# A change to a kernel

A Trainium2 kernel in raw Bass. Each change is traced through the code before it is run; then its result is given, and at the end why.

## The inputs

From the reference program:

~~~python
D_MODEL = 1024
BATCH = 1
SEQ = 256
DEPTH = 4
N_MIXERS = 3
SB_HEADS = 16
SB_HEAD_DIM = D_MODEL // SB_HEADS
SB_BLOCK = 128
SSD_EXPAND = 2
SSD_D_INNER = SSD_EXPAND * D_MODEL
SSD_HEAD_DIM = 64
SSD_HEADS = SSD_D_INNER // SSD_HEAD_DIM
SSD_GROUPS = 8
SSD_HPG = SSD_HEADS // SSD_GROUPS
SSD_STATE = 128
SSD_CONV = 4
SSD_CHUNK = 128
SSD_CONV_DIM = SSD_D_INNER + 2 * SSD_GROUPS * SSD_STATE
SSD_IN_DIM = SSD_D_INNER + SSD_CONV_DIM + SSD_HEADS
SSD_NORM_GROUP = SSD_D_INNER // SSD_GROUPS
SC_WIDTH = 3
D_FF = 2816
RMS_EPS = 1e-6
N_SB_LAYERS = (DEPTH + 2) // 3
N_SSD_LAYERS = (DEPTH + 1) // 3
N_SC_LAYERS = DEPTH // 3
kernel_name = "hybrid_sb_ssd_shortconv_macaron"
_drawn_inputs = setup_inputs
def setup_inputs(seed: int = 0) -> dict:
    key = jax.random.key(seed)
    ks = jax.random.split(key, 24)
    f32 = jnp.float32
    def wn(k, shape, fan_in):
        return jax.random.normal(k, shape, f32) * (fan_in ** -0.5)
    def gain(k, shape):
        return 1.0 + 0.01 * jax.random.normal(k, shape, f32)
    dt0 = jnp.exp(jax.random.uniform(ks[14], (N_SSD_LAYERS, SSD_HEADS), f32)
                  * (np.log(0.1) - np.log(0.001)) + np.log(0.001))
    dt_bias = dt0 + jnp.log(-jnp.expm1(-dt0))
    return {
        "x": jax.random.normal(ks[0], (BATCH, SEQ, D_MODEL), f32),
        "ffn1_norm": gain(ks[1], (DEPTH, D_MODEL)),
        "ffn1_w_gu": wn(ks[2], (DEPTH, D_MODEL, 2 * D_FF), D_MODEL),
        "ffn1_w_down": wn(ks[3], (DEPTH, D_FF, D_MODEL), D_FF),
        "mix_norm": gain(ks[4], (DEPTH, D_MODEL)),
        "ffn2_norm": gain(ks[5], (DEPTH, D_MODEL)),
        "ffn2_w_gu": wn(ks[6], (DEPTH, D_MODEL, 2 * D_FF), D_MODEL),
        "ffn2_w_down": wn(ks[7], (DEPTH, D_FF, D_MODEL), D_FF),
        "sb_w_qkv": wn(ks[8], (N_SB_LAYERS, D_MODEL, 3 * D_MODEL), D_MODEL),
        "sb_w_o": wn(ks[9], (N_SB_LAYERS, D_MODEL, D_MODEL), D_MODEL),
        "ssd_w_in": wn(ks[10], (N_SSD_LAYERS, D_MODEL, SSD_IN_DIM), D_MODEL),
        "ssd_conv_w": wn(ks[11], (N_SSD_LAYERS, SSD_CONV, SSD_CONV_DIM), SSD_CONV),
        "ssd_conv_b": 0.01 * jax.random.normal(ks[12], (N_SSD_LAYERS, SSD_CONV_DIM), f32),
        "ssd_dt_bias": dt_bias,
        "ssd_a_log": jnp.log(jax.random.uniform(ks[15], (N_SSD_LAYERS, SSD_HEADS), f32, 1.0, 16.0)),
        "ssd_d": gain(ks[16], (N_SSD_LAYERS, SSD_HEADS)),
        "ssd_norm": gain(ks[17], (N_SSD_LAYERS, SSD_D_INNER)),
        "ssd_w_out": wn(ks[18], (N_SSD_LAYERS, SSD_D_INNER, D_MODEL), SSD_D_INNER),
        "sc_w_in": wn(ks[19], (N_SC_LAYERS, D_MODEL, 3 * D_MODEL), D_MODEL),
        "sc_conv_w": wn(ks[20], (N_SC_LAYERS, SC_WIDTH, D_MODEL), SC_WIDTH),
        "sc_w_out": wn(ks[21], (N_SC_LAYERS, D_MODEL, D_MODEL), D_MODEL),
        "final_norm": gain(ks[22], (D_MODEL,)),
    }
def setup_inputs(seed=0):
    import zlib
    import numpy as np
    out = dict(_drawn_inputs(seed))
    spreads = {}
    factors = {'ffn1_norm': 5.483,
     'mix_norm': 2.973,
     'ffn2_norm': 7.427,
     'ssd_conv_b': 26.811,
     'ssd_d': 64.0,
     'ssd_norm': 56.256,
     'final_norm': 31.819}
    for name, (base, spread) in spreads.items():
        noise = np.random.default_rng([zlib.crc32(name.encode()), seed]).standard_normal(out[name].shape)
        drawn = base * np.exp(spread * noise) if base else spread * noise
        out[name] = __import__('jax').numpy.asarray(drawn.astype(out[name].dtype))
    for name, factor in factors.items():
        out[name] = (out[name] * factor).astype(out[name].dtype)
    return out
~~~

## The kernel

This version passes the check below. Parts that the changes do not touch are left out, as marked.

~~~python
from contextlib import ExitStack
import concourse.bass as bass
from concourse import mybir
F32 = mybir.dt.float32
F32R = mybir.dt.float32r
ACT = mybir.ActivationFunctionType
ALU = mybir.AluOpType
P = 128
SEQ, D, DFF = 256, 1024, 2816
HALVES = SEQ // P
KD = D // P
NB = D // 512
QUARTERS = NB * HALVES
# ... lines 14 to 28 left out
PHASES = [("ffn", 0, 0), ("attention", 0, 0), ("ffn", 0, 1),
          ("ffn", 1, 0), ("ssd", 1, 0), ("ffn", 1, 1),
          ("ffn", 2, 0), ("conv", 2, 0), ("ffn", 2, 1),
          ("ffn", 3, 0), ("attention", 3, 1), ("ffn", 3, 1)]
BLOCKS = {"ffn": 3 * GROUPS, "attention": 4 + 8 + 4, "ssd": 1 + 8 + 16 + 8, "conv": 16 + 4}
def at(value, step=None, per_step=0):
    return value if step is None else step * per_step + value
def build_trunk(nc, x, ffn1_norm, ffn1_w_gu, ffn1_w_down, mix_norm, ffn2_norm, ffn2_w_gu,
# ... lines 37 to 40 left out
    for kind, _, _ in PHASES:
# ... lines 42 to 44 left out
    n_phases = len(PHASES)
    def nth(kind, p):
        return sum(1 for k, _, _ in PHASES[:p] if k == kind)
    def before(p, **per_phase):
        return sum(per_phase.get(k, 0) for k, _, _ in PHASES[:p])
    def rows_before(p):
        return before(p, ffn=1, attention=1, conv=1)
    def raw_base(p):
        return before(p, ssd=3 * SSD_G, conv=2 * KD)
    def chan_base(p):
        return before(p, ssd=4 * SSD_G, conv=KD)
    def tap_base(p):
        return before(p, ssd=3 * 4 * SSD_G, conv=SC_W * KD)
# ... lines 58 to 60 left out
        return before(p, conv=KD)
    def mt_base(p):
        return before(p, attention=4, ssd=SSD_G, conv=KD)
    def mtp_base(p):
        return before(p, attention=4, ssd=SSD_G)
# ... lines 66 to 70 left out
    def out_blocks(kind):
        return {"attention": (12, 2), "ssd": (25, 4), "conv": (16, 2)}[kind]
    def rows(w, r0, nr, c0, nc_):
        return w[r0:r0 + nr * P, c0:c0 + nc_].rearrange("(k p) c -> p k c", p=P)
    def mixer_block(kind, index, i):
        if kind == "attention":
# ... lines 77 to 84 left out
            kh, n = divmod(i - 12, NB)
            return [(0, 512, 4, 512, rows(wo, 512 * kh, 4, 512 * n, 512))]
        if kind == "ssd":
# ... lines 88 to 99 left out
            kq, n = divmod(i - 25, NB)
# ... lines 101 to 106 left out
        kh, n = divmod(i - 16, NB)
        return [(0, 512, 4, 512, rows(wout, 512 * kh, 4, 512 * n, 512))]
    def block_columns(n):
        p = max(q for q in range(n_phases) if base[q] <= n)
        kind, i = PHASES[p][0], n - base[p]
        if kind == "ssd" and i == 0:
# ... lines 113 to 115 left out
    for p, (kind, _, index) in enumerate(PHASES):
# ... lines 117 to 129 left out
    with ctx:
# ... lines 131 to 133 left out
        def sem(name):
            return ctx.enter_context(nc.semaphore(name))
# ... lines 136 to 138 left out
        x_res = sb("x_res", [P, HALVES, D])
# ... lines 140 to 148 left out
        ident = sb("ident", [P, P])
# ... lines 150 to 157 left out
        rstd = sb("rstd", [P, 2])
        half_rstd = sb("half_rstd", [P, 2])
        rstd_diag = sb("rstd_diag", [P, HALVES, P])
# ... lines 161 to 172 left out
        xn = area(HALVES * D).rearrange("p (h c) -> p h c", h=HALVES)
# ... lines 174 to 178 left out
        v_sb = area(HALVES * D, True).rearrange("p (h c) -> p h c", h=HALVES)
# ... lines 180 to 191 left out
        z_sb = area(HALVES * SSD_INNER).rearrange("p (h c) -> p h c", h=HALVES)
# ... lines 193 to 204 left out
        bu = area(2 * SEQ).rearrange("p (b t) -> p b t", b=2)
        rstd_squared = area(SEQ)
        dt_bias_bc = sb("dt_bias_bc", [P, SSD_HEADS])
        a_log_bc = sb("a_log_bc", [P, SSD_HEADS])
        d_bc = sb("d_bc", [P, SSD_HEADS])
        dts = sb("dts", [P, 9, CH])
        acum = sb("acum", [P, CH])
        e_off = sb("e_off", [P, SSD_HEADS])
        to_end = sb("to_end", [P, SSD_HEADS])
        yss = sb("yss", [P, 2])
        yms = sb("yms", [P, 4])
        yrstd = sb("yrstd", [P, 2])
        bank = [ctx.enter_context(nc.psum_tensor(f"bank{i}", [P, 512], F32)) for i in range(8)]
        up = bank[4:6]
        tb = bank[6:8]
        def acc(i):
            return bank[i]
        stage_in = [sem(f"stage_in{i}") for i in range(STAGE_SLOTS)]
        hi_done = sem("hi_done")
        lo_done = sem("lo_done")
        block_used = sem("block_used")
        x_in = sem("x_in")
        norms_in = sem("norms_in")
        par_in = sem("par_in")
        bc_in = sem("bc_in")
        gain_in = sem("gain_in")
        out_done = sem("out_done")
        const_zero = sem("const_zero")
        const_done = sem("const_done")
        par_ps = sem("par_ps")
        par_sb = sem("par_sb")
        acc_ready = sem("acc_ready")
        x_updated = sem("x_updated")
        sq_done = sem("sq_done")
# ... lines 239 to 244 stand in the diff
        xt_ps = sem("xt_ps")
        xg_done = sem("xg_done")
        xt_hi_done = sem("xt_hi_done")
        xt_lo_done = sem("xt_lo_done")
        gate_normed = sem("gate_normed")
        silu_done = sem("silu_done")
        gated = sem("gated")
        ht_hi_done = sem("ht_hi_done")
        ht_lo_done = sem("ht_lo_done")
        mt_ps = sem("mt_ps")
        mt_src = sem("mt_src")
        mt_hi_done = sem("mt_hi_done")
        mt_lo_done = sem("mt_lo_done")
        squared_done = sem("squared_done")
        u_normed = sem("u_normed")
        xd_done = sem("xd_done")
        z_silu = sem("z_silu")
        v_ps, v_done = sem("v_ps"), sem("v_done")
# ... lines 263 to 283 left out
        def acc_wait(eng, p, i):
            kind = PHASES[p][0]
            if i == 3:
                eng.wait_ge(block_used, base[p + 1])
            elif kind == "ffn":
                eng.wait_ge(acc_ready, before(p, ffn=3, attention=2, ssd=2, conv=2) + i + 1)
            elif i == 1:
                eng.wait_ge(block_used, base[p + 1] - 1)
            else:
                eng.wait_ge(acc_ready, before(p, ffn=3, attention=2, ssd=2, conv=2) + i // 2 + 1)
        def gains(p):
            kind, layer, which = PHASES[p]
            first = 4 * KD if kind != "ffn" else gain_of[("ffn", which)]
            return first + KD * layer
        TAPS = N_NORM
        YNORM = N_NORM + N_TAP
        CBIAS = YNORM + SSD_INNER // P
        SCTAPS = CBIAS + SSD_CONV_DIM // P
        @block.sync
        def _(sp):
            def load_x(n):
                cols = slice(512 * n, 512 * (n + 1))
                sp.dma_start(x_res[:, :, cols], x[0].rearrange("(h p) c -> p h c", p=P)[:, :, cols]).then_inc(x_in, 16)
            def load_norms():
                for r0, src in ((0, ffn1_norm), (32, mix_norm), (64, ffn2_norm)):
                    sp.dma_start(par_rows[r0:r0 + 32, 0, :], src.rearrange("l (k c) -> (l k) c", c=P)).then_inc(norms_in, 16)
            def load_mixer_vectors():
                sp.dma_start(par_rows[0:N_TAP, 1, :], ssd_conv_w[0].rearrange("w (k c) -> (w k) c", c=P)).then_inc(par_in, 16)
                sp.dma_start(par_rows[0:16, 2, :], ssd_norm.rearrange("l (k c) -> (l k) c", c=P)).then_inc(par_in, 16)
                sp.dma_start(par_rows[16:48, 2, :], ssd_conv_b.rearrange("l (k c) -> (l k) c", c=P)).then_inc(par_in, 16)
                sp.dma_start(par_rows[48:72, 2, :], sc_conv_w[0].rearrange("w (k c) -> (w k) c", c=P)).then_inc(par_in, 16)
            def free_slot(n, step=None):
                if n >= STAGE_SLOTS:
                    sp.wait_ge(lo_done, at(n - STAGE_SLOTS + 1, step, LOOP_BLOCKS))
            def ffn_cols(g, step):
                return FFN_W * g if step is None else step * (2 * FFN_W) + FFN_W * g
            def load_gate_up(p, g, kh, n, step=None):
                free_slot(n, step)
                _, layer, which = PHASES[p]
                w = (ffn1_w_gu, ffn2_w_gu)[which][layer, 512 * kh:512 * (kh + 1), :].rearrange("(k p) c -> p k c", p=P)
                dst = stage[n % STAGE_SLOTS][:, :].rearrange("p (k c) -> p k c", k=4)
                for part in range(2):
                    c0 = ffn_cols(g, step) + DFF * part
                    sp.dma_start(dst[:, :, FFN_W * part:FFN_W * (part + 1)],
                                 w[:, :, bass.ds(c0, FFN_W)]).then_inc(stage_in[n % STAGE_SLOTS], 16)
            def load_down(p, g, n, step=None):
                free_slot(n, step)
                _, layer, which = PHASES[p]
                w = (ffn1_w_down, ffn2_w_down)[which][layer]
                for j in range(2):
                    r0 = ffn_cols(g, step) + P * j
                    sp.dma_start(stage[n % STAGE_SLOTS][:, D * j:D * (j + 1)],
                                 w[bass.ds(r0, P), :]).then_inc(stage_in[n % STAGE_SLOTS], 16)
            def load_group(p, g, step=None):
                load_gate_up(p, g, 0, blk_a(p, g), step)
# ... lines 339 to 347 stand in the diff
            for p, (kind, layer, index) in enumerate(PHASES):
                if kind == "ffn":
                    for g in range(0 if p > 0 else 1, LOOP_FROM):
                        load_group(p, g)
                    with sp.Fori(0, (LOOP_TO - LOOP_FROM) // 2) as step:
                        for g in (LOOP_FROM, LOOP_FROM + 1):
                            load_group(p, g, step)
                    load_group(p, GROUPS - 1)
                    load_down(p, GROUPS - 1, blk_d(p, GROUPS - 1))
                else:
                    for i in range(BLOCKS[kind]):
                        n = base[p] + i
                        free_slot(n)
                        for c0, cols, k, width, src in mixer_block(kind, index, i):
                            dst = stage[n % STAGE_SLOTS][:, 0:k * width].rearrange("p (k c) -> p k c", k=k)
                            sp.dma_start(dst[:, :, c0:c0 + cols], src).then_inc(stage_in[n % STAGE_SLOTS], 16)
            sp.dma_start(final_gain, final_norm.rearrange("(a d) -> a d", a=1).to_broadcast([P, D])).then_inc(gain_in, 16)
            for h in range(HALVES):
                sp.wait_ge(xn_done, h + 1)
                sp.dma_start(out[0, h * P:(h + 1) * P, :], xn[:, h, :]).then_inc(out_done, 16)
            sp.wait_ge(out_done, 16 * HALVES)
        @block.gpsimd
        def _(pool):
            pool.memset(ident[:, :], 0.0).then_inc(const_zero, 1)
            pool.wait_ge(const_zero, 1)
            pool.affine_select(out=ident[:, :], in_=ident[:, :], compare_op=ALU.not_equal, fill=1.0,
# ... lines 374 to 381 left out
            pool.wait_ge(const_zero, 8)
            pool.affine_select(out=upper[:, :], in_=upper[:, :], compare_op=ALU.is_ge, fill=0.0,
                               base=0, pattern=[[1, P]], channel_multiplier=-1).then_inc(const_done, 1)
            pool.affine_select(out=neg_lower[:, :], in_=neg_lower[:, :], compare_op=ALU.is_ge, fill=0.0,
                               base=0, pattern=[[-1, P]], channel_multiplier=1).then_inc(const_done, 1)
            pool.affine_select(out=keep[:, :], in_=keep[:, :], compare_op=ALU.is_gt, fill=0.0,
                               base=0, pattern=[[1, P]], channel_multiplier=-1).then_inc(const_done, 1)
            pool.affine_select(out=bar[:, :], in_=bar[:, :], compare_op=ALU.is_gt, fill=-1e30,
                               base=0, pattern=[[1, P]], channel_multiplier=-1).then_inc(const_done, 1)
            pool.dma_start(dt_bias_bc[:, :], ssd_dt_bias.to_broadcast([P, SSD_HEADS])).then_inc(bc_in, 16)
            pool.dma_start(a_log_bc[:, :], ssd_a_log.to_broadcast([P, SSD_HEADS])).then_inc(bc_in, 16)
            pool.dma_start(d_bc[:, :], ssd_d.to_broadcast([P, SSD_HEADS])).then_inc(bc_in, 16)
            def root(mean, t, result, step_sem, first, done, scale):
                pool.tensor_scalar(t[:, 2:4], mean, scale, EPS, ALU.mult, ALU.add).then_inc(step_sem, 1)
                pool.wait_ge(step_sem, first)
                pool.tensor_tensor(result, t[:, 2:4], neg_half[:, :], ALU.pow).then_inc(done, 1)
            def phase_rstd(p):
                pool.wait_ge(sq_done, QUARTERS * (p + 1))
# ... lines 400 to 406 stand in the diff
                    elif p >= 1:
                        pool.wait_ge(row_ps, rows_before(p))
                    for h in range(HALVES):
                        pool.tensor_scalar(rstd_diag[:, h, :], ident[:, :], rstd[:, h:h + 1], None,
                                           ALU.mult).then_inc(diag_done, 1)
                    pool.tensor_scalar(half_rstd[:, :], rstd[:, :], 0.5, None, ALU.mult).then_inc(diag_done, 1)
            for p in range(n_phases + 1):
                phase_rstd(p)
                if p < n_phases and PHASES[p][0] == "ssd":
                    def y_root(g):
                        pool.wait_ge(y_act, 2 * (g + 1))
                        root(yss[:, :], yms, yrstd[:, :], y_pool, g + 1, y_rstd, 1.0 / (SSD_INNER // SSD_G))
                    for g in range(SSD_G):
                        if g >= 1:
                            y_root(g - 1)
                        pool.wait_ge(tok_dve, 2 * g + 1)
                        pool.wait_ge(decay_done, 2 * g + 2)
                        for c in range(2):
                            d = decay[:, g, c, :, :]
                            pool.tensor_tensor(d, d, cb[:, c:c + 1, :].to_broadcast([P, SSD_HPG, P]),
                                               ALU.mult).then_inc(wdec_done, 1)
                    y_root(SSD_G - 1)
        @block.scalar
        def _(act):
            def split(n, step=None):
                if n >= total:
                    return
                s, q, c = n % STAGE_SLOTS, n % SPLIT_SLOTS, block_columns(n)
                act.wait_ge(stage_in[s], at(loaded[n], step, 2 * LOOP_BLOCKS // STAGE_SLOTS * 16))
                if n >= SPLIT_SLOTS:
                    act.wait_ge(block_used, at(n - SPLIT_SLOTS + 1, step, LOOP_BLOCKS))
                act.activation(w_hi[q][:, 0:c], stage[s][:, 0:c], ACT.Copy).then_inc(hi_done, 1)
            def entry(p):
                kind = PHASES[p][0] if p < n_phases else None
                def square(i):
                    h, n = i % 2, i // 2
                    if p == 0:
                        act.wait_ge(x_in, 16 * (n + 1))
                    else:
                        act.wait_ge(x_updated, QUARTERS * (p - 1) + i + 1)
                    act.activation(squares[:, i, :], x_res[:, h, 512 * n:512 * (n + 1)], ACT.Square,
                                   accum_out=ss[:, i:i + 1]).then_inc(sq_done, 1)
                def x_hi(i):
                    h, n = i % 2, i // 2
                    act.wait_ge(xg_done, QUARTERS * p + i + 1)
                    act.activation(xt_hi[:, 4 * n:4 * (n + 1), h * P:(h + 1) * P],
                                   xg[:, i, :].rearrange("p (k t) -> p k t", k=4),
                                   ACT.Copy).then_inc(xt_hi_done, 1)
                if kind is None or kind == "ssd":
# ... lines 456 to 461 stand in the diff
                if p == 0:
                    x_hi(0)
                    x_hi(1)
                    split(1)
                square(0)
                square(1)
                if p > 0:
                    x_hi(0)
                    x_hi(1)
                square(2)
                x_hi(2)
                square(3)
                x_hi(3)
            def rstd_row_copy(p):
                act.wait_ge(row_ps, rows_before(p) + 1)
                act.activation(rstd_row[:, :], tb[1][:, 0:SEQ], ACT.Copy).then_inc(row_done, 1)
            def ffn(p):
                f = nth("ffn", p)
# ... lines 480 to 482 left out
                def hidden_hi(g, step=None):
                    act.wait_ge(gated, at(GROUPS * f + g + 1, step, 2))
                    act.activation(hidden_pair(g)[0], hid.rearrange("p (j t) -> p j t", j=2),
                                   ACT.Copy).then_inc(ht_hi_done, 1)
                def group(g, step=None):
# ... lines 488 to 490 left out
                    if g == 0 and p == 0:
                        act.wait_ge(par_ps, 2)
                        act.activation(par[:, N_NORM:], tb[0][:, 0:N_TAP + N_REST], ACT.Copy).then_inc(par_sb, 1)
# ... lines 494 to 509 left out
            def attention(p):
                a = nth("attention", p)
# ... lines 512 to 518 left out
                for n in range(NB):
                    for h in range(HALVES):
                        if h == 0:
                            act.wait_ge(v_ps, NB * a + n + 1)
                        else:
                            act.wait_ge(block_used, b0 + 2 * n + 2)
                        act.activation(v_sb[:, h, 512 * n:512 * (n + 1)], bank[4 + 2 * n + h][:, :],
                                       ACT.Copy, scale=rstd[:, h:h + 1]).then_inc(v_done, 1)
# ... lines 527 to 531 left out
                def o_copy(j):
                    act.wait_ge(o_ps, 4 * a + j + 1)
                    act.activation(o_sb[:, :, :], tb[1][:, :].rearrange("p (h c) -> p h c", h=2),
                                   ACT.Copy).then_inc(o_done, 1)
                def o_hi(j):
                    act.wait_ge(mt_ps, mtp_base(p) + j + 1)
                    act.activation(mt_hi[:, 2 * j:2 * j + 2, :], tb[0][:, :].rearrange("p (j t) -> p j t", j=2),
                                   ACT.Copy).then_inc(mt_hi_done, 1)
                for j in range(4):
                    split(b0 + 8 + 2 * j)
                    for m in range(HEADS_PER_J):
                        h = HEADS_PER_J * j + m
                        H = HEADS * a + h
                        act.wait_ge(z_ps, H + 1)
                        act.activation(z_abs[:, h % 2, :], up[h % 2][:, 0:384], ACT.Abs).then_inc(abs_done, 1)
                        act.wait_ge(abs_done, H + 1)
                        act.activation(z_exp[:, h % 2, :], z_abs[:, h % 2, :], ACT.Exp, scale=-1.0).then_inc(exp_done, 1)
                        act.wait_ge(exp_done, H + 1)
# ... lines 550 to 556 stand in the diff
                        if j >= 1 and m == 3:
                            o_hi(j - 1)
# ... lines 559 to 565 stand in the diff
                split(b0 + 2)
                act.add_instruction(mybir.InstLoadActFuncSet(
                    act_func_set_id=LOG_EXP_SET, name=nc.get_next_instruction_name(),
                    engine=mybir.EngineType.Activation))
                def small_vectors():
                    act.wait_ge(cum2_ps, 1)
                    act.activation(acum[:, :], tb[1][:, 0:CH], ACT.Copy).then_inc(dt_act, 1)
                    act.wait_ge(dt_act, 5)
                    act.activation(e_off[:, :], acum[:, SSD_HEADS:CH], ACT.Exp).then_inc(dt_act, 1)
                    act.wait_ge(dt_dve, 10)
                    act.activation(to_end[:, :], dts[:, 7, 0:SSD_HEADS], ACT.Exp).then_inc(dt_act, 1)
                act.wait_ge(dt_dve, 1)
                act.activation(dts[:, 1, :], dts[:, 0, :], ACT.Abs).then_inc(dt_act, 1)
                act.wait_ge(dt_act, 1)
                act.activation(dts[:, 2, :], dts[:, 1, :], ACT.Exp, scale=-1.0).then_inc(dt_act, 1)
                act.wait_ge(dt_act, 2)
                act.activation(dts[:, 3, :], dts[:, 2, :], ACT.Ln, bias=1.0).then_inc(dt_act, 1)
                act.wait_ge(bc_in, 48)
                act.activation(dts[:, 8, 0:SSD_HEADS], a_log_bc[:, :], ACT.Exp).then_inc(dt_act, 1)
                split(b0 + 3)
                def z_copy(n):
                    for h in range(HALVES):
# ... lines 588 to 591 left out
                        act.activation(z_sb[:, h, 512 * n:512 * (n + 1)], up[h][:, :], ACT.Copy).then_inc(zz_done, 1)
# ... lines 593 to 606 left out
                def conv_first(g, c):
# ... lines 608 to 615 left out
                    act.activation(chan[:, c, :], bank[c][:, 0:SEQ], ACT.Identity,
                                   bias=par[:, CBIAS + k:CBIAS + k + 1], scale=par[:, t:t + 1]).then_inc(tap_first, 1)
# ... lines 618 to 625 left out
                def y_squares(g):
                    act.wait_ge(y_step, 5 * (g + 1))
                    for h in range(HALVES):
                        act.activation(y_sq[:, h, :], y_sb[:, h, :], ACT.Square,
                                       accum_out=yss[:, h:h + 1]).then_inc(y_act, 1)
                def y_scale(g):
                    act.wait_ge(y_rstd, g + 1)
                    for h in range(HALVES):
                        act.activation(y_sb[:, h, :], y_sb[:, h, :], ACT.Copy, scale=yrstd[:, h:h + 1])\
                           .then_inc(y_done, 1)
                def y_hi(g):
                    act.wait_ge(mt_ps, mtp_base(p) + g + 1)
                    for c in range(2):
                        k = YNORM + 2 * g + c
                        last = act.activation(mt_hi[:, 2 * g + c, :], up[0][:, c * SEQ:(c + 1) * SEQ], ACT.Copy,
                                              scale=par[:, k:k + 1])
# ... lines 642 to 644 left out
                for g in range(SSD_G):
# ... lines 646 to 650 left out
                    act.activation(b_tok, tb[1][:, 256:384], ACT.Copy).then_inc(tok_act, 1)
# ... lines 652 to 657 left out
                    act.activation(h_prev, up[1][:, 0:256], ACT.Copy).then_inc(hp_done, 1)
# ... lines 659 to 671 left out
            def conv_mixer(p):
# ... lines 673 to 675 left out
                def bu_hi(j):
                    act.wait_ge(mt_src, src_base(p) + j + 1)
                    act.activation(mt_hi[:, j, :], bu[:, j % 2, :], ACT.Copy).then_inc(mt_hi_done, 1)
                for j in range(KD):
# ... lines 680 to 685 left out
                    act.activation(u_sb[:, b, :], ch[:, b, :], ACT.Copy, scale=par[:, t:t + 1]).then_inc(tap_first, 1)
# ... lines 687 to 693 left out
            act.activation(par[:, 0:N_NORM], tb[0][:, 0:N_NORM], ACT.Copy).then_inc(par_sb, 1)
            split(0)
            for p, (kind, _, _) in enumerate(PHASES):
                entry(p)
                {"ffn": ffn, "attention": attention, "ssd": ssd, "conv": conv_mixer}[kind](p)
            entry(n_phases)
        @block.vector
        def _(dve):
            def split(n, step=None):
                if n >= total:
                    return
                s, q, c = n % STAGE_SLOTS, n % SPLIT_SLOTS, block_columns(n)
                dve.wait_ge(hi_done, at(n + 1, step, LOOP_BLOCKS))
                dve.tensor_tensor(w_lo[q][:, 0:c], stage[s][:, 0:c], w_hi[q][:, 0:c].bitcast(F32),
                                  ALU.subtract).then_inc(lo_done, 1)
            def by_column(columns, rest):
                return columns.unsqueeze(2).to_broadcast([P, columns.shape[1], rest])
            def update(p, i):
                kind = PHASES[p][0]
                h, n = i % 2, i // 2
# ... lines 714 to 720 stand in the diff
                kind = PHASES[p][0] if p < n_phases else None
                def upd(i):
                    if p >= 1:
                        update(p - 1, i)
                def gain(i):
                    n = i // 2
                    dve.wait_ge(xt_ps, QUARTERS * p + i + 1)
                    dve.tensor_tensor(xg[:, i, :].rearrange("p (k t) -> p k t", k=4),
                                      tb[i % 2][:, :].rearrange("p (k t) -> p k t", k=4),
                                      by_column(par[:, gains(p) + 4 * n:gains(p) + 4 * (n + 1)], P),
                                      ALU.mult).then_inc(xg_done, 1)
                def lo(i):
                    h, n = i % 2, i // 2
                    dve.wait_ge(xt_hi_done, QUARTERS * p + i + 1)
                    t = (slice(None), slice(4 * n, 4 * (n + 1)), slice(h * P, (h + 1) * P))
                    dve.tensor_tensor(xt_lo[t], xg[:, i, :].rearrange("p (k t) -> p k t", k=4),
                                      xt_hi[t].bitcast(F32), ALU.subtract).then_inc(xt_lo_done, 1)
                if kind is not None:
                    upd(0)
                    upd(1)
                    if kind == "ssd":
# ... lines 742 to 744 left out
                    if kind != "ssd":
# ... lines 746 to 750 left out
                    if kind != "ssd":
# ... lines 752 to 754 left out
                    if kind != "ssd":
# ... lines 756 to 759 left out
                    if kind == "ssd":
# ... lines 761 to 764 left out
                dve.wait_ge(rstd_done, p + 1)
                dve.wait_ge(gain_in, 16)
                for h in range(HALVES):
                    dve.scalar_tensor_tensor(xn[:, h, :], x_res[:, h, :], rstd[:, h:h + 1], final_gain,
                                             ALU.mult, ALU.mult).then_inc(xn_done, 1)
            def ffn(p):
                f = nth("ffn", p)
                def gate_rstd(g, step=None):
                    dve.wait_ge(block_used, at(blk_b(p, g) + 1, step, LOOP_BLOCKS))
                    if g == 0:
                        dve.wait_ge(row_done, rows_before(p) + 1)
# ... lines 776 to 805 left out
            def attention(p):
                a, b0 = nth("attention", p), base[p]
# ... lines 808 to 827 left out
                    dve.tensor_tensor(mt_lo[:, 2 * j:2 * j + 2, :], tb[0][:, :].rearrange("p (j t) -> p j t", j=2),
                                      mt_hi[:, 2 * j:2 * j + 2, :].bitcast(F32), ALU.subtract).then_inc(mt_lo_done, 1)
                dve.wait_ge(row_done, rows_before(p) + 1)
                for c in range(4):
                    qk_scale(0, c)
                for j in range(4):
                    split(b0 + 8 + 2 * j)
                    for m in range(HEADS_PER_J):
                        h = HEADS_PER_J * j + m
                        H = HEADS * a + h
                        if h >= 1:
                            weigh(h - 1)
                        dve.wait_ge(ln_done, H + 1)
                        dve.scalar_tensor_tensor(softplus[:, h % 2, :], up[h % 2][:, 0:384], 0.0,
                                                 z_ln[:, h % 2, :], ALU.max, ALU.add).then_inc(sp_step, 1)
                        dve.wait_ge(sp_step, HEADS * 2 * a + 2 * h + 1)
                        diag = softplus[:, h % 2, :].rearrange("p (b c) -> p b c", b=3)[:, 0:3:2, :]
                        dve.tensor_tensor(diag, diag, keep[:, :].unsqueeze(1).to_broadcast([P, 2, P]),
# ... lines 846 to 858 stand in the diff
                dve.wait_ge(semaphore, value)
            def ssd(p):
                b0 = base[p]
                split(b0 + 2)
                row = lambda k: dts[:, k, :]
                both = lambda v: v.unsqueeze(1).to_broadcast([P, 2, SSD_HEADS])
                pair = lambda v: v.rearrange("p (c h) -> p c h", c=2)
                dve.wait_ge(block_used, b0 + 1)
                dve.wait_ge(bc_in, 48)
                dve.tensor_tensor(pair(row(0)), pair(bank[0][:, 0:CH]), both(dt_bias_bc[:, :]), ALU.add).then_inc(dt_dve, 1)
                dve.wait_ge(dt_act, 3)
                chain(dt_dve, 2, dve.tensor_scalar(row(4), row(2), 1.0, None, ALU.add))
                chain(dt_dve, 3, dve.tensor_scalar(row(5), row(4), 1.0, None, ALU.subtract))
                chain(dt_dve, 4, dve.tensor_tensor(row(1), row(2), row(5), ALU.subtract))
                chain(dt_dve, 5, dve.reciprocal(row(2), row(4)))
                chain(dt_dve, 6, dve.tensor_tensor(row(5), row(1), row(2), ALU.mult))
                chain(dt_dve, 7, dve.scalar_tensor_tensor(row(4), row(0), 0.0, row(3), ALU.max, ALU.add))
                chain(dt_dve, 8, dve.tensor_tensor(row(6), row(4), row(5), ALU.add))
# ... lines 877 to 930 left out
                for g in range(SSD_G):
# ... lines 932 to 937 left out
                    for h in range(HALVES):
# ... lines 939 to 965 left out
            def conv_mixer(p):
# ... lines 967 to 972 left out
                for j in range(KD):
# ... lines 974 to 976 left out
                    if j == 0:
                        dve.wait_ge(row_done, rows_before(p) + 1)
# ... lines 979 to 992 left out
                    dve.wait_ge(u_normed, nth("conv", p) * KD + j + 1)
# ... lines 994 to 1001 left out
            for p, (kind, _, _) in enumerate(PHASES):
# ... lines 1003 to 1005 left out
                {"ffn": ffn, "attention": attention, "ssd": ssd, "conv": conv_mixer}[kind](p)
            entry(n_phases)
        @block.tensor
        def _(pe):
# ... lines 1010 to 1012 left out
            def x_stationary(out_, x_, w, passes, start, stop):
                for a, b in passes:
                    mm = pe.matmul(out_, x_[a], w[b], start=start and (a, b) == (0, 0), stop=stop and (a, b) == (1, 0))
                return mm
            def w_stationary(out_, x_, w, passes, start, stop):
                for a, b in passes:
                    mm = pe.matmul(out_, w[b], x_[a], start=start and (a, b) == (0, 0), stop=stop and (a, b) == (1, 0),
                                   skip_group_check=True)
                return mm
            def block_in(n, step=None):
                pe.wait_ge(lo_done, at(n + 1, step, LOOP_BLOCKS))
            def w_pair(n, c0, cols):
                q = n % SPLIT_SLOTS
                return w_hi[q][:, c0:c0 + cols], w_lo[q][:, c0:c0 + cols]
            def x_pair(k, t0=0, tokens=SEQ):
                return xt_hi[:, k, t0:t0 + tokens], xt_lo[:, k, t0:t0 + tokens]
            def transpose_entry(p, i):
                if p >= n_phases:
                    return
                h, n = i % 2, i // 2
                if p == 0:
                    pe.wait_ge(x_in, 16 * (n + 1))
                else:
                    pe.wait_ge(x_updated, QUARTERS * (p - 1) + i + 1)
# ... lines 1037 to 1043 stand in the diff
                    if PHASES[p][0] == "ssd":
                        mm = pe.matmul(out_, xk, rstd_diag[:, h, :], start=True, stop=True)
                    else:
                        mm = pe.transpose(out_, xk, ident[:, :])
                mm.then_inc(xt_ps, 1)
            def entry_early(p, i):
                if p < n_phases and PHASES[p][0] != "ssd" and i >= 1:
                    transpose_entry(p, i - 1)
            def entry_rest(p):
                if p == 0 or PHASES[p][0] == "ssd":
                    for i in range(QUARTERS - 1):
                        transpose_entry(p, i)
                if PHASES[p][0] == "ssd":
                    entry_last(p)
            def entry_last(p):
                transpose_entry(p, QUARTERS - 1)
# ... lines 1060 to 1066 stand in the diff
                mm.then_inc(row_ps, 1)
            def ffn(p):
                f = nth("ffn", p)
                def gate_up(g, kh, step=None):
                    n = (blk_a, blk_b)[kh](p, g)
                    block_in(n, step)
                    if g == 0:
                        pe.wait_ge(xt_hi_done, QUARTERS * p + 2 * kh + 2)
                    elif g == 1 and kh == 0:
                        pe.wait_ge(par_sb, 2)
                        pe.wait_ge(row_done, rows_before(p) + 1)
                    elif kh == 0:
                        pe.wait_ge(gated, at(GROUPS * f + g - 1, step, 2))
                    for passes in parts_of(g == 0):
                        if passes == PASSES[2:]:
                            pe.wait_ge(xt_lo_done, QUARTERS * p + 2 * kh + 2)
                        for c in range(4):
# ... lines 1084 to 1124 left out
            def out_part(p, kq, nb, h, ks=range(4)):
                kind = PHASES[p][0]
                first, nk = out_blocks(kind)
                n, i = base[p] + first + NB * kq + nb, 2 * nb + h
# ... lines 1129 to 1143 left out
            def out_projection(p, from_kq=0):
                for kq in range(from_kq, out_blocks(PHASES[p][0])[1]):
                    for nb in range(NB):
                        for h in range(HALVES):
# ... lines 1148 to 1154 left out
            def attention(p):
                a, b0 = nth("attention", p), base[p]
                for nb in range(NB):
                    for kh in range(2):
# ... lines 1159 to 1162 left out
                        else:
                            pe.wait_ge(row_done, rows_before(p) + 1)
                        for passes in parts_of(nb == 0):
                            if passes == PASSES[2:]:
                                pe.wait_ge(xt_lo_done, QUARTERS * p + 2 * kh + 2)
                            for h in range(HALVES):
# ... lines 1169 to 1224 left out
                def o_transpose(j):
# ... lines 1226 to 1228 left out
                    for c in range(2):
                        for h in range(HALVES):
                            mm = pe.transpose(tb[0][:, c * SEQ + h * P:c * SEQ + (h + 1) * P],
                                              o_sb[:, h, c * P:(c + 1) * P], ident[:, :])
# ... lines 1233 to 1262 left out
            def ssd(p):
                b0 = base[p]
                block_in(b0)
                for h in range(HALVES):
# ... lines 1267 to 1284 left out
                for nb in range(4):
                    for kh in range(2):
                        n = b0 + 1 + 2 * nb + kh
                        block_in(n)
                        for h in range(HALVES):
# ... lines 1290 to 1318 left out
                def x_to_tokens(g):
# ... lines 1320 to 1324 left out
                    for h in range(HALVES):
                        for c in range(2):
                            mm = pe.transpose(tb[0][:, 256 * h + P * c:256 * h + P * (c + 1)],
                                              chan[:, c, h * P:(h + 1) * P], ident[:, :])
                    mm.then_inc(tok_ps, 1)
                def scores(g):
# ... lines 1331 to 1334 left out
                    pe.transpose(tb[1][:, 256:384], chan[:, 2, 0:P], ident[:, :]).then_inc(tok_ps, 1)
# ... lines 1336 to 1352 left out
                def carried(g):
                    pe.wait_ge(hp_done, g + 1)
                    pe.matmul(up[1][:, 256:512], chan[:, 3, P:SEQ], h_prev, start=True, stop=True)
                def y_transpose(g):
                    pe.wait_ge(y_done, 2 * (g + 1))
                    for c in range(2):
                        for h in range(HALVES):
                            mm = pe.transpose(up[0][:, c * SEQ + h * P:c * SEQ + (h + 1) * P],
                                              y_sb[:, h, c * P:(c + 1) * P], ident[:, :])
                    mm.then_inc(mt_ps, 1)
                for s in range(8):
                    xbc_slice(0, s)
                for g in range(SSD_G):
                    def stream(slices):
                        for s in slices:
                            if g + 1 < SSD_G:
                                xbc_slice(g + 1, s)
                            elif s % 2 == 0:
# ... lines 1371 to 1379 stand in the diff
                    if g >= 1:
                        y_transpose(g - 1)
                    stream((6,))
                    carried(g)
                    stream((7,))
                    diagonal(g)
                for nb in range(NB):
                    for h in range(HALVES):
                        out_part(p, 1, nb, h)
                y_transpose(SSD_G - 1)
                out_projection(p, 2)
            def conv_mixer(p):
                b0 = base[p]
                for j in range(KD):
                    if j == 1:
                        pe.wait_ge(row_done, rows_before(p) + 1)
                    if j >= 2:
                        pe.wait_ge(mt_src, src_base(p) + j - 1)
# ... lines 1398 to 1416 left out
            def to_channels(rows_, c0):
                for r, n_rows, c in rows_:
                    mm = pe.transpose(tb[0][:, c - c0:c - c0 + n_rows], par_rows[0:n_rows, r, :],
                                      ident[0:n_rows, 0:n_rows])
# ... lines 1421 to 1428 left out
            for p, (kind, _, _) in enumerate(PHASES):
                entry_rest(p)
                {"ffn": ffn, "attention": attention, "ssd": ssd, "conv": conv_mixer}[kind](p)
# ... lines 1432 to 1448 left out
~~~

## The check

Each version is built for the chip and then run in the instruction-level simulator with its race detector on. The run must end, and the outputs must be finite and agree with the reference within bounds. A version can fail by a data race, a semaphore race, a deadlock, NaN or inf, wrong values, a read of memory that it has not written, or a refusal by the build. The simulator fills memory that was never written with NaN and refuses most reads of bytes that still belong to an earlier tile. The race detector takes semaphore waits and drains, with what follows from them, as order. Queue order serves between TensorE's matmuls and transposes, except in the row-tile case below; on another engine it does not order a compute instruction's write after an earlier compute instruction's read, whatever the distance. It also counts as data races, when nothing orders them, two engines on one PSUM bank and 32-partition quadrant, reads included; two matmuls from different row tiles of one tiling mode into one bank and quadrant; and two Pool instructions in which different Q7 cores both read or both write the same 16 partitions, the cores being counted from each operand's start partition. A wait on an engine's compute instruction covers its earlier compute instructions. Most reads of SBUF or PSUM bytes last written under another tensor's name are refused, padding included.

## Change 1, to the kernel above

~~~diff
--- before.py
+++ after.py
@@ -239,6 +239,7 @@
         rms_step = sem("rms_step")
         rstd_done = sem("rstd_done")
         diag_done = sem("diag_done")
+        ssd_diag = sem("ssd_diag")
         row_ps = sem("row_ps")
         row_done = sem("row_done")
         xn_done = sem("xn_done")
@@ -339,9 +340,9 @@
                 load_gate_up(p, g, 1, blk_b(p, g), step)
                 if g >= 1:
                     load_down(p, g - 1, blk_d(p, g - 1), step)
-            load_x(0)
             load_norms()
             load_gate_up(0, 0, 0, blk_a(0, 0))
+            load_x(0)
             load_x(1)
             load_gate_up(0, 0, 1, blk_b(0, 0))
             load_mixer_vectors()
@@ -400,7 +401,7 @@
                 pool.tensor_tensor(ms[:, 0:2], ss[:, 0:2], ss[:, 2:4], ALU.add).then_inc(rms_step, 1)
                 pool.wait_ge(rms_step, 2 * p + 1)
                 root(ms[:, 0:2], ms, rstd[:, :], rms_step, 2 * p + 2, rstd_done, 1.0 / D)
-                if p < n_phases:
+                if p < n_phases and PHASES[p][0] != "ssd":
                     pool.wait_ge(rstd_done, p + 1)
                     if p >= 1 and PHASES[p - 1][0] == "ssd":
                         pool.wait_ge(xt_ps, QUARTERS * p)
@@ -456,6 +457,10 @@
                     for i in range(QUARTERS):
                         square(i)
                     if kind == "ssd":
+                        act.wait_ge(rstd_done, p + 1)
+                        for h in range(HALVES):
+                            act.activation(rstd_diag[:, h, :], ident[:, :], ACT.Copy,
+                                           scale=rstd[:, h:h + 1]).then_inc(ssd_diag, 1)
                         for i in range(QUARTERS):
                             x_hi(i)
                     return
@@ -550,7 +555,7 @@
                         act.activation(z_ln[:, h % 2, :], z_exp[:, h % 2, :], ACT.Ln, bias=1.0).then_inc(ln_done, 1)
                         if h >= 1:
                             attend(h - 1)
-                        if m == 1:
+                        if m == 1 and j < 3:
                             split(b0 + 9 + 2 * j)
                         if j >= 1 and m == 2:
                             o_copy(j - 1)
@@ -559,7 +564,7 @@
                 attend(HEADS - 1)
                 o_copy(3)
                 o_hi(3)
-                for i in (16, 17):
+                for i in (15, 16, 17):
                     split(b0 + i)
             def ssd(p):
                 b0 = base[p]
@@ -714,7 +719,7 @@
                 acc_wait(dve, p, i)
                 xq = x_res[:, h, 512 * n:512 * (n + 1)]
                 if kind == "ffn" and i == 0:
-                    dve.wait_ge(diag_done, 3 * (p + 1))
+                    dve.wait_ge(diag_done, 3 * (rows_before(p) + 1))
                 dve.scalar_tensor_tensor(xq, acc(i)[:, :], half_rstd[:, h:h + 1] if kind == "ffn" else 1.0, xq,
                                          ALU.mult, ALU.add).then_inc(x_updated, 1)
             def entry(p):
@@ -846,13 +851,14 @@
                                           ALU.mult).then_inc(sp_done, 1)
                         if j >= 1 and m == 3:
                             o_lo(j - 1)
-                        if m == 2:
+                        if m == 2 and j < 3:
                             split(b0 + 9 + 2 * j)
                         if j < 3 and m >= 2:
                             qk_scale(j + 1, 2 * m - 4)
                             qk_scale(j + 1, 2 * m - 3)
                 weigh(HEADS - 1)
                 o_lo(3)
+                split(b0 + 15)
                 split(b0 + 16)
             def chain(semaphore, value, instruction):
                 instruction.then_inc(semaphore, 1)
@@ -1037,7 +1043,7 @@
                 if i >= 2:
                     pe.wait_ge(xg_done, QUARTERS * p + i - 1)
                 if PHASES[p][0] == "ssd":
-                    pe.wait_ge(diag_done, 3 * p + 2)
+                    pe.wait_ge(ssd_diag, 2 * nth("ssd", p) + h + 1)
                 for k in range(4):
                     xk = x_res[:, h, 512 * n + k * P:512 * n + (k + 1) * P]
                     out_ = tb[i % 2][:, k * P:(k + 1) * P]
@@ -1060,7 +1066,7 @@
             def rstd_to_row(p):
                 if p == 0:
                     pe.wait_ge(const_done, 5)
-                pe.wait_ge(diag_done, 3 * p + 2)
+                pe.wait_ge(diag_done, 3 * rows_before(p) + 2)
                 pe.wait_ge(xg_done, QUARTERS * (p + 1))
                 for h in range(HALVES):
                     mm = pe.matmul(tb[1][:, h * P:(h + 1) * P], ones[:, :], rstd_diag[:, h, :], start=True, stop=True)
@@ -1371,9 +1377,9 @@
                                 i = s // 2
                                 pe.wait_ge(tap_done, tap_count(p, g, i, 3))
                                 out_part(p, 0, i // 2, i % 2)
-                    stream((0, 1, 2))
+                    stream((0, 1))
                     x_to_tokens(g)
-                    stream((3,))
+                    stream((2, 3))
                     scores(g)
                     stream((4, 5))
                     state(g)
~~~

### Trace

**Step 1. Hunks in order.**
- New semaphore `ssd_diag`.
- SP: `load_x(0)` moves behind `load_norms()` and the first `load_gate_up`; touches `x_in`, `x_res`.
- Pool: phase `ssd` no longer writes `rstd_diag` or `half_rstd`, nor increments `diag_done`.
- ACT `entry`: for `ssd`, two `Copy` activations from `ident`, scaled by `rstd`, into `rstd_diag`, each incrementing `ssd_diag`.
- ACT and DVE `attention`: the split of block `b0 + 15` moves from j = 3 to after `o_hi(3)` and `o_lo(3)`.
- DVE `update`: threshold `3 * (rows_before(p) + 1)`.
- PE `transpose_entry`: waits `ssd_diag`. PE `rstd_to_row`: threshold `3 * rows_before(p) + 2`.
- PE `ssd`: slice 2 moves from before `x_to_tokens(g)` to after it.

**Step 2. `diag_done` arithmetic.** Pool adds three per phase that is not ssd: two diagonals and `half_rstd`. `PHASES` holds ssd only at p = 4. `rows_before(p)` counts ffn, attention and conv, so it is p up to p = 4, then p - 1.
- p = 0: diagonals stand at 2, `half_rstd` at 3. PE waits 2, `update(0, 0)` waits 3.
- p = 3: 9 before; PE waits 11, DVE waits 12.
- p = 5: `rows_before` is 4, so 12 before; PE waits 14, DVE waits 15, and Pool makes 13, 14, 15.
- p = 11: `rows_before` is 10; PE waits 32, DVE waits 33, and Pool ends at 33.

Old thresholds such as `3 * p + 2` at p = 5 would have asked for 17; both printed users are renumbered. Any user in the omitted lines cannot be checked.

**Step 3. `half_rstd` in phase 4.** Does anyone need the missing value? `update` takes `half_rstd` only if `kind == "ffn"`; for ssd it takes 1.0. Updates of phase 3 run in `entry(4)` and want phase 3's value, which now stays in place. Phase 5 rewrites it after `pool.wait_ge(sq_done, 24)`, and those squares wait `x_updated`, so phase 3's DVE reads are long past.

**Step 4. The ACT diagonal: reads.** `rstd` is ordered by `act.wait_ge(rstd_done, p + 1)`, value 5: `root` increments once per phase, so 5 is phase 4's. `ident` was written by Pool early; a wait on Pool's later instruction covers its earlier ones. Operands are SBUF, and a `[P, 1]` scale on `Copy` is the form `v_sb` uses; the Trainium skill (ScalarE: Activation LUTs) allows scale as a per-partition pointer and says copy sits in every table set. The values are rstd × 1 and rstd × 0, as Pool made them.

**Step 5. The ACT diagonal: the write.** Who last read `rstd_diag`? PE's `rstd_to_row(3)`, whose last matmul increments `row_ps` to 4. Pool used to take a wait on that count before writing; ACT has no such line in `entry`. The suspicion is a write after read with only queue order. But `rstd_row_copy(3)` on ACT waits `row_ps, rows_before(3) + 1`, which is 4, provided phase 3's `ffn` calls it. The call is in omitted lines; there is independent proof. `gate_rstd` on DVE at g = 0 waits `row_done, rows_before(p) + 1`, and only `rstd_row_copy` increments `row_done`, so ACT must call it in each ffn. Pool's earlier write of phase 3 precedes that matmul through `diag_done`. This closes both hazards.

**Step 6. PE's new wait and the next overwrite.** i = 0 to 3 gives h = 0, 1, 0, 1, waits 1, 2, 1, 2 on `ssd_diag`, with `nth("ssd", 4)` = 0. Only ACT increments it, in order, so each wait has one source. The old wait also brought Pool's ordering behind it; the new one comes after `rstd_done` 5 and ACT's squares, which carries the same. Phase 5's Pool writes wait `xt_ps, QUARTERS * p` = 20, which is phase 4's fourth transpose, after both diagonal halves are read. ACT's write reaches Pool through the same chain. `ms` and `rstd`: phase 5 rewrites wait `sq_done` 24, and ACT issued those squares after waiting `rstd_done` 5 and after its own reads. The two diagonal reads of `rstd` on ACT precede squares whose increments cover them.

**Step 7. Can phase 4's entry cycle?** ACT squares need `x_updated` 16; DVE needs `diag_done` 12, already made. Pool needs `sq_done` 20 from ACT, then gives `rstd_done` 5. ACT gives `ssd_diag`, PE transposes, DVE gains, ACT `x_hi`. Nothing in Pool's path waits for PE. The chain runs forward.
At p = 12, `p < n_phases` short-circuits before `PHASES[12]`, and ACT's new block is inside `kind == "ssd"`.

**Step 8. The load order.** No SP wait lies between the starts, since blocks 0 and 1 are fresh slots if `STAGE_SLOTS` covers them. `load_x(0)` still precedes `load_x(1)`. A possible race: `x_in >= 16` with two DMAs on one semaphore. The DMA page of the Trainium skill warns that such a count may be filled by the later one. Before the change nothing made SP wait between these two either; the hunk brings them closer but changes no order relation. What remains is a residual risk: the detector's relation is identical, though arrival times are closer. Both halves have equal size, `load_x(0)` being issued first. Norms and stage blocks count on other semaphores, so their thresholds stay.

**Step 9. Block 15 in attention.** ACT order is 8, 9, 10, 11, 12, 13, 14, then 15, 16, 17. DVE order is 8 to 14, then 15, 16. `hi_done` and `lo_done` are counted by n, and the order is still monotone. ACT's 17 can need at most the use of an earlier block, and DVE supplies 15 directly after `o_lo(3)`.
Can PE want block 15 before `o_transpose(3)`? ACT's `o_hi(3)` waits `mt_ps` from it, so that would deadlock. `divmod(i - 12, NB)` gives 15 as kh = 1, n = 1, needing channels 4 to 7 of `mt`, half of them from j = 3. A full `out_part` must follow `o_transpose(3)`. `out_part` has a `ks` argument that could run channels 4 and 5 earlier; lines 1233 to 1262 are omitted, so that use is open. This is the weakest place.

**Step 10. Slice 2.** For g < 7 it is `xbc_slice(g + 1, 2)`; for g = 7, `out_part(p, 0, 1 // 1 // 2, 1)` should read i = 1, hence nb 0, h 1, after its `tap_done` wait. Correction of notation only: slices 0, 2 give i = 0, 1. At g = 7 bank 1 is written later than before, with tokens in `tb[0]`, another bank. Slice order 0 to 7 and hence `block_used` order is kept. Transposes of group g read `chan` of g, finished taps that do not need slice 2 of g + 1 as data. Any consumer that leaned on the `tok_ps` increment of `x_to_tokens(g)` to cover slice 2 would lose that; consumers' waits in 608 to 615 are omitted. Overwriting `chan` for g + 1 only gains from an earlier transpose.

**Step 11. Weighing.** No printed line yields a fault. The riskiest new access is ACT's write of `rstd_diag`; it is closed by `act.wait_ge(row_ps, rows_before(p) + 1)` of phase 3, with `xt_ps` 20 closing the far side. The rest hangs on a partial use of block 15 and on hidden `diag_done` users, either of which would hang. The forecast is a pass, with deadlock as the alternative.

Verdict before the run: it passes the check (chance of passing: 77 in 100).

### Result

The version failed with a semaphore race.

~~~text
SemaphoreRace: PE (I-5661) waits for semaphore $106 x_in >= 16, which can be met by SP (I-57) (incremented it to 16) and also by SP (I-58) (incremented it to 32): on hardware the wait may pass after either.
~~~

## Trying a fix

Step 8 names this hazard but discounts it. PE I-5661 is the x_in >= 16 wait for half 0; SP I-57 is load_x(0), I-58 load_x(1), adjacent since the move. Each half needs its own semaphore; an SP wait would instead hold back the later loads. ACT's square has the same threshold in its code.

~~~diff
--- before.py
+++ after.py
@@ -224,5 +224,5 @@
         lo_done = sem("lo_done")
         block_used = sem("block_used")
-        x_in = sem("x_in")
+        x_in = [sem(f"x_in{n}") for n in range(NB)]
         norms_in = sem("norms_in")
         par_in = sem("par_in")
@@ -305,5 +305,5 @@
             def load_x(n):
                 cols = slice(512 * n, 512 * (n + 1))
-                sp.dma_start(x_res[:, :, cols], x[0].rearrange("(h p) c -> p h c", p=P)[:, :, cols]).then_inc(x_in, 16)
+                sp.dma_start(x_res[:, :, cols], x[0].rearrange("(h p) c -> p h c", p=P)[:, :, cols]).then_inc(x_in[n], 16)
             def load_norms():
                 for r0, src in ((0, ffn1_norm), (32, mix_norm), (64, ffn2_norm)):
@@ -443,5 +443,5 @@
                     h, n = i % 2, i // 2
                     if p == 0:
-                        act.wait_ge(x_in, 16 * (n + 1))
+                        act.wait_ge(x_in[n], 16)
                     else:
                         act.wait_ge(x_updated, QUARTERS * (p - 1) + i + 1)
@@ -1038,5 +1038,5 @@
                 h, n = i % 2, i // 2
                 if p == 0:
-                    pe.wait_ge(x_in, 16 * (n + 1))
+                    pe.wait_ge(x_in[n], 16)
                 else:
                     pe.wait_ge(x_updated, QUARTERS * (p - 1) + i + 1)
~~~

Each of the two semaphores gets one increment of 16, so a wait for 16 has a single source. PE and ACT both wait for half 0 before half 1, and each access reads the half it waited for. The load order stays. One more semaphore is taken, and a left-out user of x_in would break the build. The first fault may also have hidden a fault in block 15 or slice 2. Chance of passing: 82 in 100.

The patched version passed the check.

The run confirms that a semaphore for each half closes the race, and it shows no second fault that the first had hidden (the patched version was not run on a chip). The patch cures the fault: each wait for 16 has a single source. It adds no wait, keeps the moved `load_x(0)`, and gives up no overlap, only one more semaphore. No printed wait shows the same slip elsewhere.

## Why change 1 failed

The deciding rule is that, where nothing else shows the waiter that the counted DMA has landed, an increment of another DMA which its wait did not count is safe only when it is ordered after the wait or after the increments that the wait counted. The second load had neither order. The Trainium skill (DMA: Bandwidth & Descriptors) gives the hardware side: each SDMA engine posts its own +1, so early engines of one DMA can fill the count while parts of another are missing. A chip could then transpose stale columns of `x_res`.

Before the change five other DMAs, three for the norms and two gate-up parts, lay between the two loads. They put no SP wait between the two. The printed text does not settle why the checker accepted that order.

The trace in hindsight. Step 8 went wrong. It raised the right suspicion and cited the right warning, then set it aside with "changes no order relation" and "`load_x(0)` being issued first". The first reason leans on the passing kernel, and the second takes issue order for completion order. Its claim that "the detector's relation is identical" is contradicted by the result, since the checker accepted the old order and refused the new one. `16 * (n + 1)` at n = 0 accepts 16 increments from any mixture of the two loads. That line and the skill's rule of one semaphore per in-flight slot were enough to name the fault before the run, though not to tell why the earlier kernel had passed.

Step 11's "No printed line yields a fault" is therefore false. So is its claim that the rest hangs only on block 15 and on hidden `diag_done` users: it leaves out the shared `x_in` count.

Step 10 garbles an index in its `out_part` expression, though the values it then gives are right. At g = 7, slice 2 gives `i = s // 2` = 1, and `out_part(p, 0, i // 2, i % 2)` gets nb = 0, h = 1.

The open worries of steps 2 and 9, hidden `diag_done` users and block 15, concern code that the repair leaves alone. The patched version keeps it, and neither worry hung in the simulator.

To carry over. When two DMAs share a semaphore, next to each other or not, check each wait below their combined total. If no wait orders the second DMA after the first has landed, and no other wait shows the waiter that the first has landed, the count does not identify the first, whatever the issue order suggests.
